# A change to a kernel

A Trainium2 kernel in raw Bass. Each change is traced through the code before it is run; then its result is given, and at the end why.

## The inputs

From the reference program:

~~~python
D_MODEL = 1024
BATCH = 1
SEQ = 1024
DEPTH = 2
GRID_W = 64
D_MIX = 1024
EPS = 1e-6
POOL_WIDTH = 256
POOL_WINDOWS = (2, 4, 8, 16)
POOL_GROUPS = 4
POOL_GDIM = POOL_WIDTH // POOL_GROUPS
ATTN_HEADS = 8
ATTN_KV_HEADS = 2
HEAD_DIM = 64
ATTN_GROUP = ATTN_HEADS // ATTN_KV_HEADS
ATTN_WIDTH = ATTN_HEADS * HEAD_DIM
KV_WIDTH = ATTN_KV_HEADS * HEAD_DIM
Q_BLOCK = 128
ROPE_THETA = 10000.0
GDN_HEADS = 4
GDN_DK = 64
GDN_DV = 64
GDN_QK_WIDTH = GDN_HEADS * GDN_DK
GDN_WIDTH = GDN_HEADS * GDN_DV
GDN_CONV = 5
GDN_CHUNK = 64
N_DIR = 2
D_FF = 2816
FFN_CONV = 3
IN_SIZES = (POOL_WIDTH, ATTN_WIDTH, KV_WIDTH, KV_WIDTH, GDN_QK_WIDTH, GDN_QK_WIDTH, GDN_WIDTH, GDN_WIDTH, N_DIR * GDN_HEADS, N_DIR * GDN_HEADS)
D_IN = sum(IN_SIZES)
kernel_name = "hybrid_pool_gqa_gdn_encoder"
_drawn_inputs = setup_inputs
def setup_inputs(seed: int = 0) -> dict:
    key = jax.random.key(seed)
    ks = jax.random.split(key, 20)
    f32 = jnp.float32
    nrm = lambda k, shape, scale: jax.random.normal(k, shape, f32) * scale
    x = jax.random.normal(ks[0], (BATCH, SEQ, D_MODEL), f32)
    pre_mix_norm = 1.0 + nrm(ks[1], (DEPTH, D_MODEL), 0.02)
    post_mix_norm = 1.0 + nrm(ks[2], (DEPTH, D_MODEL), 0.02)
    pre_ffn_norm = 1.0 + nrm(ks[3], (DEPTH, D_MODEL), 0.02)
    post_ffn_norm = 1.0 + nrm(ks[4], (DEPTH, D_MODEL), 0.02)
    w_in = nrm(ks[5], (DEPTH, D_MODEL, D_IN), D_MODEL ** -0.5)
    pool_w = nrm(ks[6], (DEPTH, POOL_GROUPS, POOL_GDIM, POOL_GDIM), POOL_GDIM ** -0.5)
    pool_scale = 1.0 + nrm(ks[7], (DEPTH, POOL_WIDTH), 0.1)
    q_norm = 1.0 + nrm(ks[8], (DEPTH, HEAD_DIM), 0.02)
    k_norm = 1.0 + nrm(ks[9], (DEPTH, HEAD_DIM), 0.02)
    gdn_conv = nrm(ks[10], (DEPTH, GDN_CONV, 2 * GDN_QK_WIDTH + GDN_WIDTH), GDN_CONV ** -0.5)
    gdn_a_log = jnp.log(jax.random.uniform(ks[11], (DEPTH, N_DIR, GDN_HEADS), f32, 1.0, 16.0))
    dt = jnp.exp(jax.random.uniform(ks[12], (DEPTH, N_DIR, GDN_HEADS), f32, jnp.log(0.001), jnp.log(0.1)))
    gdn_dt_bias = dt + jnp.log(-jnp.expm1(-dt))
    gdn_norm = 1.0 + nrm(ks[13], (DEPTH, GDN_DV), 0.02)
    w_out = nrm(ks[14], (DEPTH, D_MIX, D_MODEL), D_MIX ** -0.5)
    w_up = nrm(ks[15], (DEPTH, D_MODEL, 2 * D_FF), D_MODEL ** -0.5)
    ffn_conv = nrm(ks[16], (DEPTH, FFN_CONV, 2 * D_FF), FFN_CONV ** -0.5)
    w_down = nrm(ks[17], (DEPTH, D_FF, D_MODEL), D_FF ** -0.5)
    return {"x": x, "pre_mix_norm": pre_mix_norm, "post_mix_norm": post_mix_norm, "pre_ffn_norm": pre_ffn_norm, "post_ffn_norm": post_ffn_norm, "w_in": w_in, "pool_w": pool_w, "pool_scale": pool_scale, "q_norm": q_norm, "k_norm": k_norm, "gdn_conv": gdn_conv, "gdn_a_log": gdn_a_log, "gdn_dt_bias": gdn_dt_bias, "gdn_norm": gdn_norm, "w_out": w_out, "w_up": w_up, "ffn_conv": ffn_conv, "w_down": w_down}
def setup_inputs(seed=0):
    import zlib
    import numpy as np
    out = dict(_drawn_inputs(seed))
    spreads = {}
    factors = {'post_ffn_norm': 3.478, 'q_norm': 8.0, 'k_norm': 8.0, 'gdn_norm': 4.722}
    for name, (base, spread) in spreads.items():
        noise = np.random.default_rng([zlib.crc32(name.encode()), seed]).standard_normal(out[name].shape)
        drawn = base * np.exp(spread * noise) if base else spread * noise
        out[name] = __import__('jax').numpy.asarray(drawn.astype(out[name].dtype))
    for name, factor in factors.items():
        out[name] = (out[name] * factor).astype(out[name].dtype)
    return out
~~~

## The kernel

This version passes the check below. Parts that the changes do not touch are left out, as marked.

~~~python
from contextlib import ExitStack
import numpy as np
import concourse.bass as bass
from concourse import mybir
F32 = mybir.dt.float32
F32R = mybir.dt.float32r
ACT = mybir.ActivationFunctionType
ALU = mybir.AluOpType
AX = mybir.AxisListType
P = 128
DEPTH, T, D = 2, 1024, 1024
KT = D // P
HALF = T // 2
EPS = 1e-6
HD = 64
NQT = 4
NCH = 16
CH = 64
NDP = 4
FT = 22
PARTS = FT // 2
POOL_T, Q_T, K_T, V_T, GK_T, GQ_T, GV_T, Z_T = 0, 2, 6, 7, 8, 10, 12, 14
# ... lines 23 to 25 left out
MIX_T = 8
# ... lines 27 to 30 left out
RING = 3
# ... lines 32 to 36 left out
def _plan():
    uses, jobs, at = [0] * 4, [0] * 4, {}
    def add(name, pair, job, times=1):
        at[name] = (pair, uses[pair], jobs[pair])
# ... lines 41 to 46 left out
    def job(name):
        add(name, 2 + flip[0], True)
        flip[0] ^= 1
    for u in range(6, N_IN):
        add(("in", u), u % 2, False)
        for name in MIX_JOBS.get(u, []):
            job(name)
# ... lines 54 to 60 stand in the diff
        job(("gn", pr))
    for u in range(N_OUT):
        add(("out", u), u % 2, False)
# ... lines 64 to 71 left out
MIX_JOBS = {
    8: [("hn", 0)],
    9: [("hn", 1), ("hn", 2), "gp"],
    10: [("hn", 3), ("bc", 0), ("bc", 1)],
    11: [("hn", 4), ("bc", 2), ("bc", 3)],
    12: [("rope", 4), ("gram", 0), ("gram", 1)],
# ... lines 78 to 88 stand in the diff
    with ExitStack() as ctx:
        KB = 1024
        base = 1152
        R1, R2, R3, RW = base, base + 64 * KB, base + 128 * KB, base + 160 * KB
        RC = RW + 36 * KB
        cursor = [RC]
        def at(name, shape, dt, off):
            return nc.alloc_sbuf_tensor_at(name, shape, dt, offset=off)
        def small(name, shape, dt=F32):
            n = int(np.prod(shape[1:])) * 4
            off = cursor[0]
# ... lines 100 to 111 stand in the diff
        decayed = at("decayed", [P, NDP, CH], F32, R2 + 4 * KB * K_T + 2 * KB)
        v_new = at("v_new", [P, 2, NDP, CH], F32, R2 + 4 * KB * V_T)
        h = at("h", [P, KT, T], F32, R3)
        att = at("att", [P, NDP * NCH, CH], F32, R3)
        ng = at("ng", [P, NDP * NCH, CH], F32, R3 + 16 * KB)
        sys_ = at("sys", [P, CH, CH], F32, R3 + 16 * KB)
        tt = at("tt", [P, NDP * NCH, CH], F32, R3 + 16 * KB)
        of = at("of", [P, NDP, NCH, CH], F32, R3 + 16 * KB)
# ... lines 120 to 123 left out
        nsq, nacc, nrs, nxf = proj[:, 0:2, :], proj[:, 2, :], proj[:, 3, :], proj[:, 4:6, :]
# ... lines 125 to 136 left out
        ident, bones, perm = (cst[:, i * P:(i + 1) * P] for i in range(3))
        ones = cst[:, 3 * P:4 * P]
        selbc = cst[:, 4 * P:8 * P].rearrange("p (d m) -> p d m", d=NDP)
# ... lines 140 to 145 left out
        gb = small("gb", [P, T])
        gp = small("gp", [P, 8, NCH])
        glt = small("glt", [P, NCH, NDP])
        skb = small("skb", [P, NDP, NCH])
        skg = small("skg", [P, NDP, NCH])
        beta_i = small("beta_i", [P, CH])
        beta_n = small("beta_n", [P, CH])
        sneg = small("sneg", [P, 1])
# ... lines 154 to 165 stand in the diff
        assert cursor[0] <= 229368, cursor[0]
        ps = nc.alloc_psum_tensor("ps", [P, 8, HALF], F32)
        def sem(name):
            return ctx.enter_context(nc.semaphore(name))
# ... lines 170 to 176 left out
        unit_done = [sem(f"unit_done{s}") for s in range(RING)]
        pair_free = [sem(f"pair_free{q}") for q in range(4)]
# ... lines 179 to 184 stand in the diff
        sq_added = sem("sq_added")
        rs_ready = sem("rs_ready")
        xf_ready = sem("xf_ready")
# ... lines 188 to 214 left out
        t_back = sem("t_back")
# ... lines 216 to 227 left out
        y_ready = sem("y_ready")
        rinv_ready = sem("rinv_ready")
# ... lines 230 to 237 stand in the diff
        su_ready = sem("su_ready")
        st_ready = sem("st_ready")
        ot_ready = sem("ot_ready")
# ... lines 241 to 253 left out
        def pair_before(layer, name, extra=0):
            q, n, _ = USE[name]
            return pair_free[q], layer * PAIR_USES[q] + n + extra
        def job_at(layer, name, extra=0):
            q, _, n = USE[name]
            return job_done[q], layer * PAIR_JOBS[q] + n + extra + 1
        def pair_after(layer, name):
            return pair_before(layer, name, 1)
        def banks(name):
            q = USE[name][0]
            return ps[:, 2 * q:2 * q + 2, :].rearrange("p a t -> p (a t)")
        def bank(q, half):
# ... lines 266 to 271 stand in the diff
            return vec[:, bass.ds(V_FCONV + 3 * which * FT + 3 * f + tap, 1)]
        def down_jobs(layer, q, parts):
            return layer * PAIR_JOBS[q] + USE[("down", q - 2)][2] + 4 * parts
        def inst(dp, t):
            return dp * NCH + (t if dp < 2 else NCH - 1 - t)
        block = ctx.enter_context(nc.Block())
        @block.sync
        def _(sp):
# ... lines 280 to 289 left out
                sp.dma_start(stg[:, s, :], weights[bass.ds(row, 1)].rearrange("a p n -> (a p) n"))\
                  .then_inc(w_loaded[s], 16)
# ... lines 292 to 300 stand in the diff
                sp.dma_start(proj[:, 0:2, :], tables).then_inc(tab_in, 16)
                with sp.Fori(0, 4) as it:
# ... lines 303 to 307 left out
                for d in range(2):
                    sp.dma_start(b_dram[d], gb[32 * d:32 * d + 4, :]).then_inc(b_out, 16)
                sp.wait_ge(b_out, 32 * (layer + 1))
                sp.dma_start(beta_i[:], b_dram.rearrange("d r (c f) -> (d r c) f", f=CH)).then_inc(b_back, 16)
                for pr in range(2):
                    sp.wait_ge(*pair_after(layer, ("gram", pr)))
# ... lines 314 to 323 left out
                for d in range(2):
                    for e in range(2):
                        sp.dma_start(tt[64 * e:64 * e + 64, 32 * d:32 * d + 32, :],
                                     t_dram[d * 64 + e * 32:d * 64 + e * 32 + 32].rearrange("i p f -> p i f"))\
                          .then_inc(t_back, 16)
                sp.wait_ge(y_ready, 8 * (layer + 1))
# ... lines 330 to 332 left out
                sp.wait_ge(h_out, 32 * layer + 16)
# ... lines 334 to 340 stand in the diff
                    for j in range(RING):
                        load(layer, 1, 14 + j, it, RING)
                sp.wait_ge(h_out, 32 * layer + 32)
# ... lines 344 to 350 stand in the diff
        def _(pool):
# ... lines 352 to 356 left out
            def x_lo_tiles(layer, n, src):
                for k in range(1, KT, 2):
# ... lines 359 to 364 stand in the diff
                x_lo_tiles(layer, 0, lambda k: nxf[:, k % 2, :])
# ... lines 366 to 396 left out
                for gi in range(2):
# ... lines 398 to 413 left out
                    for r, S in ((slice(0, 64), B), (slice(64, P), A)):
# ... lines 415 to 420 left out
                        pool.tensor_tensor(S, S, edge[r, gi, 0:1].to_broadcast([64, T]), ALU.mult)
                        pool.drain()
# ... lines 423 to 428 stand in the diff
                for dp in range(NDP):
                    pool.tensor_tensor(kg[:, dp * NCH:(dp + 1) * NCH, :],
                                       proj[:, GK_T + dp % 2, :].rearrange("p (c f) -> p c f", f=CH),
# ... lines 432 to 434 left out
                    split_lo(layer, 1, u)
# ... lines 436 to 446 stand in the diff
                s, n = unit(stream, u, it, stride)
# ... lines 448 to 453 left out
            def square(layer, norm, k, src):
                act.wait_ge(sq_added, 32 * layer + 8 * norm + (k - 1 if norm or k >= 2 else 0))
                sq = late_work if norm == 3 else proj
# ... lines 457 to 463 stand in the diff
                act.wait_ge(s, v)
                act.activation(row, banks(name), ACT.Ln, scale=1.0 / D, bias=eps1[:, 0:1])\
                    .then_inc(pair_free[USE[name][0]], 1)
                act.drain()
                act.activation(row, row, ACT.Exp, scale=-0.5).then_inc(rs_ready, 1)
            def x_hi_norm(layer, sub):
                for k in range(KT):
                    act.wait_ge(xf_ready, 16 * layer + 8 * sub + k + 1)
# ... lines 472 to 474 left out
            with act.Fori(0, DEPTH) as layer:
# ... lines 476 to 590 left out
                vt = banks("vt").rearrange("p (a e f) -> p a e f", a=8, e=2)
                act.activation(va[:, :, 0, 0:HD], vt[:, :, 0, :], ACT.Copy)
# ... lines 593 to 598 stand in the diff
                    act.activation(prob[:, kt % 2, :], bank_pair(1 + kt % 2), ACT.Exp, scale=HD ** -0.5)\
                       .then_inc(prob_ready, 1)
                def first_of_next(n):
                    act.wait_ge(score_ready, 8 * n + 9)
                    act.wait_ge(pv_done, 8 * n + 7)
                    act.activation(prob[:, 0, :], bank_pair(1), ACT.Exp, scale=HD ** -0.5).then_inc(prob_ready, 1)
                def head(i, e, ahead):
# ... lines 606 to 619 left out
                    act.activation(rinv[r, :], rinv[r, :], ACT.Exp, scale=-1.0).then_inc(rinv_ready, 1)
# ... lines 621 to 627 left out
                for g in range(2):
                    s, v = job_at(layer, ("pool", g))
                    act.wait_ge(s, v)
                    act.activation(proj[:, POOL_T + g, :], banks(("pool", g)), ACT.Copy,
# ... lines 632 to 641 stand in the diff
                       .then_inc(pair_free[USE[("u", dp)][0]], 1)
# ... lines 643 to 645 left out
                for t in range(NCH):
# ... lines 647 to 661 stand in the diff
                    act.wait_ge(s, v)
                    r = of[:, 2 + g, :, :].rearrange("p c f -> p (c f)")
                    act.activation(r, banks(("gn", g)), ACT.Ln, scale=1.0 / HD, bias=eps1[:, 0:1])\
                       .then_inc(pair_free[USE[("gn", g)][0]], 1)
                    act.drain()
                    act.activation(r, r, ACT.Exp, scale=-0.5).then_inc(ors, 1)
                act.wait_ge(y_ready, 8 * (layer + 1))
# ... lines 669 to 672 left out
                for u in range(N_OUT):
# ... lines 674 to 678 left out
                    act.wait_ge(sq_added, 32 * layer + 8 + u - 1)
                    act.activation(nsq[:, u % 2, :], banks(("out", u)), ACT.Square).then_inc(sq_ready, 1)
# ... lines 681 to 716 left out
        def _(dve):
# ... lines 718 to 722 left out
            def wait_job(layer, name):
                dve.wait_ge(*job_at(layer, name))
            def norm_col(norm, k):
                return vec[:, V_NORM + 8 * norm + k:V_NORM + 8 * norm + k + 1]
            def add_squares(layer, norm, work):
                sq, acc = work[:, 0:2, :], work[:, 2, :]
                dve.wait_ge(sq_ready, 32 * layer + 8 * norm + 2)
                dve.tensor_tensor(acc, sq[:, 0, :], sq[:, 1, :], ALU.add).then_inc(sq_added, 2)
                for k in range(2, KT):
                    dve.drain()
                    dve.wait_ge(sq_ready, 32 * layer + 8 * norm + k + 1)
                    dve.tensor_tensor(acc, acc, sq[:, k % 2, :], ALU.add).then_inc(sq_added, 1)
# ... lines 735 to 738 left out
            def norm_x(layer, sub):
                dve.wait_ge(rs_ready, 4 * layer + 2 * sub + 1)
                for k in range(KT):
                    if k >= 2:
                        x_hi_before = 24 * layer + 16 * sub + k - 1
                        if k % 2 == 0:
                            x_lo_tile(layer, 2 * sub, k - 2, nxf[:, 0, :])
                            dve.drain()
# ... lines 747 to 752 stand in the diff
            def combine(layer, sub, rs):
                dve.wait_ge(rs_ready, 4 * layer + 2 * sub + 2)
                dve.wait_ge(h_back, 16 * (2 * layer + sub + 1))
# ... lines 756 to 773 stand in the diff
                    for j in range(RING):
# ... lines 775 to 778 left out
                        for n, tap in enumerate((0, 1, 3, 4)):
# ... lines 780 to 782 left out
                            ins = dve.scalar_tensor_tensor(tile[:, a:b], acc[:, a + tap - 2:b + tap - 2], w,
                                                           tile[:, a:b], ALU.mult, ALU.add)
                        ins.then_inc(pair_free[j], 1)
# ... lines 786 to 788 left out
                dve.tensor_scalar(u_, e_, 1.0, None, ALU.add).then_inc(gate_u, 1)
# ... lines 790 to 823 left out
                    tile, swapped = proj[:, HN_TILES[j], :], banks(("rope", j))
# ... lines 825 to 829 left out
                    dve.tensor_tensor(tile, tile, swapped, ALU.add).then_inc(free(("rope", j)), 1)
                def by_chunk(ap):
                    return ap.rearrange("p (c f) -> p c f", f=CH)
# ... lines 833 to 868 left out
                for pr in range(2):
                    dve.drain()
                    wait_job(layer, ("gram", pr))
                    for dp in (pr, 2 + pr):
                        i = slice(dp * NCH, (dp + 1) * NCH)
                        ins = dve.tensor_tensor(ng[:, i, :], by_chunk(banks(("gram", pr))), (ng if dp < 2 else att)[:, i, :], ALU.mult)
# ... lines 875 to 878 left out
                for pr in range(2):
                    wait_job(layer, ("kq", pr))
                    for dp in (pr, 2 + pr):
                        i = slice(dp * NCH, (dp + 1) * NCH)
                        ins = dve.tensor_tensor(att[:, i, :], by_chunk(banks(("kq", pr))), att[:, i, :], ALU.mult)
                    ins.then_inc(free(("kq", pr)), 1)
# ... lines 885 to 892 left out
                def q_lo_split(i, e, n):
                    r = slice(64 * e, 64 * e + 64)
# ... lines 895 to 905 stand in the diff
                                      mask8[0:8].unsqueeze(2).to_broadcast([8, 8, P]), ALU.mult).then_inc(mrow_ready, 1)
# ... lines 907 to 917 left out
                dve.tensor_copy(kb[64:72].rearrange("p e (a b) -> p (e a) b", b=P), ones[64:72, :].unsqueeze(1).to_broadcast([8, 16, P]))\
                   .then_inc(kv_ready, 1)
# ... lines 920 to 931 stand in the diff
                    dve.tensor_tensor(proj[r, bass.ds(Q_T + i, 1), :].rearrange("p a t -> p (a t)"),
# ... lines 933 to 958 stand in the diff
                dve.wait_ge(*pair_after(layer, ("u", NDP - 2)))
                dve.wait_ge(sc_exp, layer + 1)
                dve.memset(state[:, 0], 0.0).then_inc(st_ready, 1)
                for t in range(NCH):
# ... lines 963 to 966 left out
                    dve.tensor_tensor(v_new[:, t % 2], u_all[:, t], by_dp(0), ALU.subtract).then_inc(vnew_ready, 1)
                    if t < NCH - 1:
                        dve.wait_ge(su_ready, (NCH - 1) * layer + t + 1)
                        dve.tensor_tensor(state[:, (t + 1) % 2], decayed[:], by_dp(1), ALU.add).then_inc(st_ready, 1)
                dve.wait_ge(ot_out, NCH * (layer + 1))
                for gi in range(2):
                    dve.tensor_tensor(of[:, gi], of[:, gi], of[:, 2 + gi], ALU.add).then_inc(osum, 1)
                for k in (0, 2, 4):
                    x_lo_tile(layer, 1, k, proj[:, Y_TILES[k], :])
                for gi in range(2):
                    dve.wait_ge(ors, 2 * layer + gi + 1)
                    o = of[:, gi].rearrange("p c f -> p (c f)")
                    dve.scalar_tensor_tensor(o, o, vec[:, V_GN:V_GN + 1], of[:, 2 + gi].rearrange("p c f -> p (c f)"), ALU.mult, ALU.mult)
                    dve.drain()
                    dve.tensor_tensor(proj[:, Z_T + gi, :], proj[:, Z_T + gi, :], o, ALU.mult).then_inc(ygdn, 1)
# ... lines 982 to 988 stand in the diff
                def conv3(which, f, buf):
                    acc = bank_pair(which)
                    dve.scalar_tensor_tensor(buf[:, 1:T], acc[:, 0:T - 1], ffn_tap(f, which, 0), buf[:, 1:T], ALU.mult, ALU.add)
                    dve.drain()
                    dve.scalar_tensor_tensor(buf[:, 0:T - 1], acc[:, 1:T], ffn_tap(f, which, 2), buf[:, 0:T - 1], ALU.mult, ALU.add)\
                       .then_inc(pair_free[which], 1)
                def up_part(p, par, first=False):
                    for b in range(2):
# ... lines 997 to 1006 left out
                        dve.tensor_tensor(pr_[:, b, :], cg[:, b, :], cv[:, b, :], ALU.mult).then_inc(prod_done, 1)
# ... lines 1008 to 1028 left out
        def _(pe):
            def wait_free(layer, name, extra=0):
                pe.wait_ge(*pair_before(layer, name, extra))
# ... lines 1032 to 1056 left out
            def wide_job(layer, name, lhsT, rhs, owed_slot=None):
                wait_free(layer, name)
                q = USE[name][0]
                for half in range(2):
                    ins = pe.matmul(bank(q, half), lhsT, rhs[:, halves(half)], start=True, stop=True)
                    if half == 0 and owed_slot is not None:
                        ins.then_inc(unit_done[owed_slot], 1)
                ins.then_inc(job_done[q], 1)
            def per_head(products):
                for n, (lhsT, rhs, out, r) in enumerate(products):
                    if n == 0:
                        ins = pe.matmul(out[:], lhsT(2), rhs, start=True, stop=True)
                    else:
                        ins = pe.matmul(out[r], lhsT(1), rhs, start=True, stop=True)
                return ins
            def chunk_job(layer, name, operands, order=range(NCH)):
                wait_free(layer, name)
                q = USE[name][0]
                products = []
                for c in order:
                    for e in range(2):
                        r = slice(64 * e, 64 * e + 64)
# ... lines 1079 to 1091 stand in the diff
                    wait_free(layer, name)
                    q = USE[name][0]
                    for c in range(NCH):
                        for e in range(2):
                            ins = pe.matmul(bank(q, 0)[64 * e:64 * e + 64, 8 * c:8 * c + 8], gb[:, cols(c)], selt[:, e, :],
                                            start=True, stop=True)
                    ins.then_inc(job_done[q], 1)
                    return
                if name == "vt":
                    wait_free(layer, name)
                    q = USE[name][0]
                    pe.wait_ge(*pair_after(layer, ("in", IN_ORDER.index(V_T))))
                    for a in range(8):
                        ins = pe.matmul(bank(q, a // 4)[:, (a % 4) * P:(a % 4 + 1) * P], proj[:, V_T, a * P:(a + 1) * P], ident,
                                        start=True, stop=True)
                    ins.then_inc(job_done[q], 1)
                    return
                kind, j = name
                if kind == "hn":
                    pe.wait_ge(hsq_ready, 9 * layer + j + 1)
                    wide_job(layer, name, bones, wk[:, j % 3, :])
# ... lines 1113 to 1119 stand in the diff
                    chunk_job(layer, name, lambda r, c: (lambda n: proj[r, GK_T + j, cols(c, n)], proj[r, GK_T + j, cols(c)]))
                elif kind == "kq":
                    pe.wait_ge(hn_done, 9 * layer + 4)
                    chunk_job(layer, name, lambda r, c: (lambda n: proj[r, GK_T + j, cols(c, n)], proj[r, GQ_T + j, cols(c)]))
                elif kind in ("ktok", "vtok"):
                    t = (GK_T if kind == "ktok" else GV_T) + j
                    pe.wait_ge(silu_done, 6 * (layer + 1))
# ... lines 1127 to 1133 stand in the diff
                        project(layer, 0, j, j, it, RING, filling=0 if j == 0 else None)
                for u in range(6, N_IN):
# ... lines 1136 to 1142 stand in the diff
                    if pairs == 1 or qt >= 2:
                        pe.wait_ge(smax_used, 8 * n + qt - (pairs - 1))
                    for half in range(2):
                        ins = pe.matmul(bank(qt % pairs, half), qa[:, e, qt * P:(qt + 1) * P], ka[:, e, halves(half)], start=True, stop=True)
                    ins.then_inc(smax_ready, 1)
                def transpose_maxima(e, n):
                    pe.wait_ge(smax_used, 8 * n + 8)
                    pe.matmul(ps[0:8, 0, 0:P], nmax[:, e, :], ident, start=True, stop=True).then_inc(mt_ready, 1)
                def values(e, n, kt):
# ... lines 1152 to 1154 left out
                    for half in range(2):
                        ins = pe.matmul(bank(3, half), va[:, kt, e, :], prob[:, kt % 2, halves(half)], start=(kt == 0), stop=(kt == 7))
                    ins.then_inc(pv_done, 1)
# ... lines 1158 to 1182 left out
                pe.wait_ge(kv_ready, 2 * layer + 1)
                pe.wait_ge(*pair_after(layer, ("in", 15)))
# ... lines 1185 to 1195 stand in the diff
                with pe.Fori(0, NQT - 1) as i:
                    head(i, 0, False)
                    head(i, 1, False)
# ... lines 1199 to 1218 stand in the diff
                pairs = [(dp, slice(64 * e, 64 * e + 64), slice(dp * CH, (dp + 1) * CH)) for dp in range(NDP) for e in range(2)]
                for t in range(NCH):
                    if t >= 2:
                        pe.wait_ge(ot_out, NCH * layer + t - 1)
# ... lines 1223 to 1247 stand in the diff
                        wait_free(layer, "gate", f)
                        project(layer, 1, u + 2 * b, 0, it, stride, filling=2 if (stride == 0 and b == 0) else None,
# ... lines 1250 to 1252 left out
                def down(p, par, u, it=0, stride=0, owed=False):
# ... lines 1254 to 1257 left out
                    for m in range(KT):
# ... lines 1259 to 1261 left out
                        for b in range(2):
                            if m == 0 and b == 1:
                                wait_weights(layer, 1, u + 1, it, stride)
                            for n, (w, x) in enumerate(((wh, 0), (wh, 1), (wl, 0))):
                                for half in range(2):
                                    ins = pe.matmul(bank(q, half), w[:, (u + b) % RING, c], hid[:, 2 * par + b, x, halves(half)],
# ... lines 1268 to 1284 left out
    bones = (p[:, None] // HD == p[None, :] // HD).astype(np.float32)
    perm = (p[:, None] == (p ^ 16)[None, :]).astype(np.float32)
    ones = np.ones((P, P), np.float32)
    selbc = np.zeros((P, NDP, P), np.float32)
# ... lines 1289 to 1303 left out
    axis, half, n = f // 32, f // 16 % 2, f % 16
# ... lines 1305 to 1322 left out
        cols = np.full(64, -1)
# ... lines 1324 to 1340 left out
    cols = _in_columns()
# ... lines 1342 to 1354 left out
    order = [up[:, i] for i in (0, FT, 1, FT + 1)]
# ... lines 1356 to 1406 left out
~~~

## The check

Each version is built for the chip and then run in the instruction-level simulator with its race detector on. The run must end, and the outputs must be finite and agree with the reference within bounds. A version can fail by a data race, a semaphore race, a deadlock, NaN or inf, wrong values, a read of memory that it has not written, or a refusal by the build. The simulator fills memory that was never written with NaN and refuses most reads of bytes that still belong to an earlier tile. The race detector takes semaphore waits and drains, with what follows from them, as order. Queue order serves between TensorE's matmuls and transposes, except in the row-tile case below; on another engine it does not order a compute instruction's write after an earlier compute instruction's read, whatever the distance. It also counts as data races, when nothing orders them, two engines on one PSUM bank and 32-partition quadrant, reads included; two matmuls from different row tiles of one tiling mode into one bank and quadrant; and two Pool instructions in which different Q7 cores both read or both write the same 16 partitions, the cores being counted from each operand's start partition. A wait on an engine's compute instruction covers its earlier compute instructions. Most reads of SBUF or PSUM bytes last written under another tensor's name are refused, padding included.

## Change 1, to the kernel above

~~~diff
--- before.py
+++ after.py
@@ -54,7 +54,6 @@
     for g in range(2):
         job(("pool", g))
     for dp in range(NDP):
-        job(("egq", dp))
         job(("u", dp))
         job(("w", dp))
     for pr in range(2):
@@ -78,11 +77,13 @@
     13: [("hn", 5), ("hn", 6), ("kq", 0), ("kq", 1)],
     14: [("rope", 5), ("rope", 6), ("ktok", 0), ("ktok", 1), ("hn", 7)],
     15: [("rope", 7), ("hn", 8), ("vtok", 0), ("vtok", 1), ("rope", 8)],
-    16: ["vt"],
+    16: ["vt", ("egq", 0), ("egq", 1), ("egq", 2), ("egq", 3)],
 }
 USE, PAIR_USES, PAIR_JOBS = _plan()
 HN_TILES = [GK_T, GK_T + 1, GQ_T, GQ_T + 1, K_T, Q_T, Q_T + 1, Q_T + 2, Q_T + 3]
 CONST_COLS = 9 * P + 24
+H_POOL = [1, 3, 5]
+H_VECTOR = [k for k in range(KT) if k not in H_POOL]
 PADW = 16
 OWED_SLOT = (N_OUT + 3) % RING
 def build(nc, x_in, weights, vecs, pool_w, consts, tables, edges_in, out, h_dram, n_dram, t_dram, b_dram):
@@ -100,12 +101,12 @@
             cursor[0] += (n + 31) // 32 * 32
             return at(name, shape, dt, off)
         xs = at("xs", [P, 2, KT, T], F32R, R1)
-        qg = at("qg", [P, NDP * NCH, CH], F32, R1 + 48 * KB)
+        qg = at("qg", [P, NDP * NCH, CH], F32, R1 + 32 * KB)
         pad = at("pad", [P, 2, T + 2 * PADW], F32, R1)
         tr = at("tr", [P, CH, CH], F32, R1 + 16 * KB)
         u_all = at("u_all", [P, NCH, NDP, CH], F32, R1)
         wt = at("wt", [P, NDP * NCH, CH], F32, R1 + 16 * KB)
-        kg = at("kg", [P, NDP * NCH, CH], F32, R1 + 32 * KB)
+        kg = at("kg", [P, NDP * NCH, CH], F32, R1 + 48 * KB)
         proj = at("proj", [P, 16, T], F32, R2)
         hid = at("hid", [P, 4, 2, T], F32R, R2)
         state = at("state", [P, 2, NDP, CH], F32, R2 + 4 * KB * K_T)
@@ -154,12 +155,9 @@
         eps1 = small("eps1", [P, 1])
         eps64 = small("eps64", [P, 1])
         nmax = small("nmax", [P, 2, 8])
-        pad_at = cursor[0]
-        bv = small("bv", [P, T])
-        kbg = small("kbg", [P, T])
-        egq = small("egq", [P, T])
-        wk = at("wk", [P, 3, T], F32, pad_at)
-        ocp = kbg
+        opnd = small("opnd", [P, 3, T])
+        wk = opnd
+        ocp = opnd[:, 1, :]
         started = small("started", [P, 3])
         TMP = 600
         tmp = small("solve_tmp", [P, TMP])
@@ -179,6 +177,8 @@
         job_done = {2: sem("job_done2"), 3: sem("job_done3")}
         h_in = sem("h_in")
         h_tiles = sem("h_tiles")
+        h_pool = sem("h_pool")
+        mixed = sem("mixed")
         h_out = sem("h_out")
         h_back = sem("h_back")
         sq_ready = sem("sq_ready")
@@ -230,8 +230,7 @@
         sc_ready = sem("sc_ready")
         sc_exp = sem("sc_exp")
         qg_ready = sem("qg_ready")
-        bv_ready = sem("bv_ready")
-        kbg_ready = sem("kbg_ready")
+        opnd_ready = sem("opnd_ready")
         kg_ready = sem("kg_ready")
         ws_ready = sem("ws_ready")
         vnew_ready = sem("vnew_ready")
@@ -266,6 +265,14 @@
             return ps[:, 2 * q + half, :]
         def halves(half):
             return slice(half * HALF, (half + 1) * HALF)
+        def h_tile(subs, k):
+            if k in H_POOL:
+                return h_pool, len(H_POOL) * subs + H_POOL.index(k) + 1
+            return h_tiles, len(H_VECTOR) * subs + H_VECTOR.index(k) + 1
+        def cols(c, n=1):
+            return slice(c * CH, (c + n) * CH)
+        def flat(ap):
+            return ap.rearrange("p a f -> p (a f)")
         def bank_pair(q):
             return ps[:, 2 * q:2 * q + 2, :].rearrange("p a t -> p (a t)")
         def ffn_tap(f, which, tap):
@@ -292,9 +299,10 @@
             with sp.Fori(0, DEPTH) as layer:
                 for u in range(RING):
                     load(layer, 0, u)
-                sp.wait_ge(h_tiles, 16 * layer + KT)
+                sp.wait_ge(h_tiles, 10 * layer + 5)
                 sp.dma_start(vec[:], vecs[bass.ds(layer, 1)].rearrange("a p n -> (a p) n")).then_inc(vec_in, 16)
                 sp.dma_start(pw[:].rearrange("p a n -> p (a n)"), pool_w[bass.ds(layer, 1)].rearrange("a p n -> (a p) n")).then_inc(vec_in, 16)
+                sp.wait_ge(xf_ready, 16 * layer + 8)
                 sp.dma_start(h_dram, h[:]).then_inc(h_out, 16)
                 sp.wait_ge(x_lo_odd, 12 * layer + 4)
                 sp.wait_ge(x_lo_even, 12 * layer + 4)
@@ -334,7 +342,7 @@
                 sp.dma_start(h[:], h_dram).then_inc(h_back, 16)
                 for u in range(RING, 13):
                     load(layer, 1, u)
-                sp.wait_ge(h_tiles, 16 * layer + 2 * KT)
+                sp.wait_ge(xf_ready, 16 * layer + 16)
                 sp.dma_start(h_dram, h[:]).then_inc(h_out, 16)
                 load(layer, 1, 13)
                 with sp.Fori(0, (N_S2 - 14) // RING) as it:
@@ -344,7 +352,8 @@
                 sp.wait_ge(hid_lo, FT * layer + FT)
                 sp.wait_ge(hid_hi, FT * layer + FT)
                 sp.dma_start(h[:], h_dram).then_inc(h_back, 16)
-            sp.wait_ge(h_tiles, 16 * DEPTH + KT)
+            for k in H_VECTOR[-1], H_POOL[-1]:
+                sp.wait_ge(*h_tile(2 * DEPTH, k))
             sp.dma_start(out, h[:]).then_inc(out_done, 16)
             sp.wait_ge(out_done, 16)
         @block.gpsimd
@@ -359,6 +368,10 @@
                     pool.wait_ge(x_hi, 24 * layer + 8 * n + k + 1)
                     pool.tensor_tensor(xs[:, 1, k, :], src(k), xs[:, 0, k, :].bitcast(F32), ALU.subtract)\
                         .then_inc(x_lo_odd, 1)
+            def add_mixed(layer, sub):
+                for n, k in enumerate(H_POOL):
+                    pool.wait_ge(mixed, 3 * (2 * layer + sub) + n + 1)
+                    pool.tensor_tensor(h[:, k, :], h[:, k, :], proj[:, MIX_T + k, :], ALU.add).then_inc(h_pool, 1)
             with pool.Fori(0, DEPTH) as layer:
                 for u in range(2):
                     split_lo(layer, 0, u)
@@ -423,6 +436,7 @@
                         ins = pool.tensor_tensor(tile[r], S, tile[r], ALU.subtract)
                     ins.then_inc(pooled, 1)
                 pool.drain()
+                pool.wait_ge(y_ready, 8 * (layer + 1))
                 pool.wait_ge(sc_exp, layer + 1)
                 for pr in range(2):
                     pool.wait_ge(*pair_after(layer, ("ktok", pr)))
@@ -436,11 +450,13 @@
                 x_lo_tiles(layer, 1, lambda k: proj[:, Y_TILES[k], :])
                 for u in range(2, 10):
                     split_lo(layer, 1, u)
+                add_mixed(layer, 0)
                 x_lo_tiles(layer, 2, lambda k: nxf[:, k % 2, :])
                 split_lo(layer, 1, 10)
                 with pool.Fori(0, (N_S2 - 11) // RING) as it:
                     for j in range(RING):
                         split_lo(layer, 1, 11 + j, it, RING)
+                add_mixed(layer, 1)
         @block.scalar
         def _(act):
             def split_hi(layer, stream, u, it=0, stride=0):
@@ -457,7 +473,7 @@
                 act.activation(sq[:, k % 2, :], src, ACT.Square).then_inc(sq_ready, 1)
             def squares_of_h(layer, sub):
                 for k in range(KT):
-                    act.wait_ge(h_tiles, 16 * layer + 8 * sub + k + 1)
+                    act.wait_ge(*h_tile(2 * layer + sub, k))
                     square(layer, 2 * sub, k, h[:, k, :])
             def rsqrt_row(layer, name, row=nrs):
                 s, v = job_at(layer, name)
@@ -593,6 +609,11 @@
                 act.activation(va[:, :, 1, HD:P], vt[:, :, 1, :], ACT.Copy).then_inc(pair_free[USE["vt"][0]], 1)
                 for part in range(2):
                     q_hi_split(0, 1, part)
+                for dp in range(NDP):
+                    s, v = job_at(layer, ("egq", dp))
+                    act.wait_ge(s, v)
+                    act.activation(flat(qg[:, dp * NCH:(dp + 1) * NCH, :]), banks(("egq", dp)), ACT.Exp)\
+                       .then_inc(pair_free[USE[("egq", dp)][0]], 1)
                 def probabilities(n, kt):
                     act.wait_ge(score_ready, 8 * n + kt + 1)
                     act.wait_ge(pv_done, 8 * n + kt - 1 if kt else 8 * n)
@@ -632,10 +653,6 @@
                                    scale=vec[:, V_PSCALE + g:V_PSCALE + g + 1])\
                        .then_inc(pair_free[USE[("pool", g)][0]], 1)
                 for dp in range(NDP):
-                    s, v = job_at(layer, ("egq", dp))
-                    act.wait_ge(s, v)
-                    act.wait_ge(qg_ready, 4 * layer + dp)
-                    act.activation(egq[:], banks(("egq", dp)), ACT.Exp).then_inc(pair_free[USE[("egq", dp)][0]], 1)
                     s, v = job_at(layer, ("u", dp))
                     act.wait_ge(s, v)
                     act.activation(u_all[:, :, dp, :], banks(("u", dp)).rearrange("p (c f) -> p c f", f=CH), ACT.Copy)\
@@ -647,15 +664,14 @@
                     act.wait_ge(ot_ready, NCH * layer + t + 1)
                     for d, c in ((0, t), (1, NCH - 1 - t)):
                         ins = act.activation(of[:, 2 * d:2 * d + 2, c, :],
-                                             ps[:, 2 + t % 2, 128 * d:128 * d + 128].rearrange("p (a f) -> p a f", f=CH),
+                                             ps[:, 2 + 2 * (t % 2):4 + 2 * (t % 2), cols(d)],
                                              ACT.Copy)
                     ins.then_inc(ot_out, 1)
                 for u in range(2):
                     split_hi(layer, 1, u)
-                osq = (kbg, bv)
                 for g in range(2):
                     act.wait_ge(osum, 2 * layer + g + 1)
-                    act.activation(osq[g][:], of[:, g, :, :].rearrange("p c f -> p (c f)"), ACT.Square)\
+                    act.activation(opnd[:, g, :], of[:, g, :, :].rearrange("p c f -> p (c f)"), ACT.Square)\
                        .then_inc(osq_ready, 1)
                 for g in range(2):
                     s, v = job_at(layer, ("gn", g))
@@ -747,6 +763,8 @@
                         else:
                             dve.wait_ge(x_hi, x_hi_before)
                             dve.wait_ge(x_lo_odd, 12 * layer + 8 * sub + (k - 1) // 2)
+                    if k in H_POOL:
+                        dve.wait_ge(*h_tile(2 * layer + sub, k))
                     dve.scalar_tensor_tensor(nxf[:, k % 2, :], h[:, k, :], norm_col(2 * sub, k), nrs, ALU.mult, ALU.mult)\
                        .then_inc(xf_ready, 1)
                 x_lo_tile(layer, 2 * sub, KT - 2, nxf[:, 0, :])
@@ -756,18 +774,20 @@
                 for k in range(KT + 1):
                     if k < KT:
                         m = proj[:, MIX_T + k, :]
-                        dve.scalar_tensor_tensor(m, m, norm_col(2 * sub + 1, k), rs, ALU.mult, ALU.mult)
-                    dve.drain()
-                    if k > 0:
+                        ins = dve.scalar_tensor_tensor(m, m, norm_col(2 * sub + 1, k), rs, ALU.mult, ALU.mult)
+                        if k in H_POOL:
+                            ins.then_inc(mixed, 1)
+                    if k > 0 and k - 1 not in H_POOL:
+                        dve.drain()
                         dve.tensor_tensor(h[:, k - 1, :], h[:, k - 1, :], proj[:, MIX_T + k - 1, :], ALU.add)\
                            .then_inc(h_tiles, 1)
             dve.memset(eps1[:], EPS).then_inc(consts_made, 1)
             dve.memset(eps64[:], EPS * HD).then_inc(consts_made, 1)
             dve.wait_ge(consts_in, 32)
             dve.wait_ge(h_in, 16)
-            dve.memset(started[:, 0:1], 0.0).then_inc(h_tiles, KT)
+            dve.memset(started[:, 0:1], 0.0).then_inc(h_tiles, len(H_VECTOR))
+            dve.memset(started[:, 2:3], 0.0).then_inc(h_pool, len(H_POOL))
             with dve.Fori(0, DEPTH) as layer:
-                add_squares(layer, 0, proj)
                 dve.wait_ge(vec_in, 32 * (layer + 1))
                 norm_x(layer, 0)
                 with dve.Fori(0, 2) as it:
@@ -895,11 +915,13 @@
                     dve.wait_ge(q_hi, n + 1)
                     dve.tensor_tensor(qb[0:64, e, :], proj[r, bass.ds(Q_T + i, 1), :].rearrange("p a t -> p (a t)"),
                                       qa[r, e, :].bitcast(F32), ALU.subtract).then_inc(q_lo, 1)
-                def maxima(e, n, pairs=1):
-                    for qt in range(8):
+                def maxima(e, n, pairs=1, first=0, last=8):
+                    for qt in range(first, last):
                         b = 2 * (qt % pairs)
                         dve.wait_ge(smax_ready, 8 * n + qt + 1)
                         dve.reduce_max(nmax[:, e, qt:qt + 1], ps[:, b:b + 2, :], AX.XY, negate=True).then_inc(smax_used, 1)
+                    if last < 8:
+                        return
                     dve.wait_ge(mt_ready, n + 1)
                     dve.tensor_tensor(qb[64:72, e, :].rearrange("p (a b) -> p a b", b=P),
                                       ps[0:8, 0, 0:P].unsqueeze(1).to_broadcast([8, 8, P]),
@@ -920,12 +942,13 @@
                 def head(i, e, ahead):
                     n = 8 * layer + 2 * i + e
                     if ahead >= 1:
-                        maxima(1 - e, n + 1)
+                        maxima(1 - e, n + 1, first=2)
                     dve.drain()
                     dve.wait_ge(pv_done, 8 * n + 8)
                     dve.tensor_copy(ocp[:], bank_pair(3)).then_inc(o_copied, 1)
                     if ahead >= 2:
                         q_lo_split(i + 1, e, n + 2)
+                        maxima(e, n + 2, last=2)
                     r = slice(64 * e, 64 * e + 64)
                     dve.drain()
                     dve.wait_ge(rinv_ready, n + 1)
@@ -933,26 +956,36 @@
                                       ocp[r, :], rinv[r, :], ALU.mult).then_inc(y_ready, 1)
                 maxima(0, 8 * layer, pairs=2)
                 q_lo_split(0, 1, 8 * layer + 1)
+                maxima(1, 8 * layer + 1, last=2)
                 with dve.Fori(0, NQT - 1) as i:
                     head(i, 0, 2)
                     head(i, 1, 2)
                 head(NQT - 1, 0, 1)
                 head(NQT - 1, 1, 0)
+                dve.drain()
                 dve.wait_ge(pooled, 2 * (layer + 1))
-                for dp in range(NDP):
-                    pr = dp % 2
-                    dve.wait_ge(*pair_after(layer, ("egq", dp)))
-                    dve.tensor_tensor(qg[:, dp * NCH:(dp + 1) * NCH, :], by_chunk(proj[:, GQ_T + pr, :]), by_chunk(egq[:]), ALU.mult)\
-                       .then_inc(qg_ready, 1)
-                    if dp >= 1:
-                        wait_job(layer, ("w", dp - 1))
-                    dve.tensor_tensor(by_chunk(bv[:]), by_chunk(proj[:, GV_T + pr, :]),
-                                      gp[:, dp, :].unsqueeze(2).to_broadcast([P, NCH, CH]), ALU.mult).then_inc(bv_ready, 1)
-                    dve.tensor_tensor(by_chunk(kbg[:]), by_chunk(proj[:, GK_T + pr, :]),
-                                      skb[:, dp, :].unsqueeze(2).to_broadcast([P, NCH, CH]), ALU.mult).then_inc(kbg_ready, 1)
+                def operand(i):
+                    dp = i // 2
+                    src, by = ((GK_T, skb), (GV_T, gp))[i % 2 == 0]
+                    dve.tensor_tensor(by_chunk(opnd[:, i % 3, :]), by_chunk(proj[:, src + dp % 2, :]),
+                                      by[:, dp, :].unsqueeze(2).to_broadcast([P, NCH, CH]), ALU.mult).then_inc(opnd_ready, 1)
+                def w_out(dp):
                     wait_job(layer, ("w", dp))
                     dve.tensor_copy(wt[:, dp * NCH:(dp + 1) * NCH, :], by_chunk(banks(("w", dp))))\
                        .then_inc(free(("w", dp)), 1)
+                for i in range(2 * NDP):
+                    if i >= 3:
+                        if i % 2 == 0:
+                            w_out((i - 3) // 2)
+                        else:
+                            wait_job(layer, ("u", (i - 3) // 2))
+                    operand(i)
+                for dp in (2, 3):
+                    for half in range(2):
+                        k = 2 * (dp - 2) + half
+                        q = qg[:, k * NCH:(k + 1) * NCH, :]
+                        dve.tensor_tensor(q, by_chunk(proj[:, GQ_T + k % 2, :]), q, ALU.mult).then_inc(qg_ready, 1)
+                    w_out(dp)
                 def by_dp(b):
                     return ps[:, b, 0:NDP * CH].rearrange("p (a f) -> p a f", f=CH)
                 dve.wait_ge(*pair_after(layer, ("u", NDP - 1)))
@@ -982,7 +1015,6 @@
                 x_lo_tile(layer, 1, 6, proj[:, Y_TILES[6], :])
                 add_squares(layer, 1, proj)
                 combine(layer, 0, nrs)
-                add_squares(layer, 2, proj)
                 norm_x(layer, 1)
                 dve.wait_ge(h_out, 32 * layer + 32)
                 dve.memset(proj[:, MIX_T:MIX_T + KT, :], 0.0)
@@ -1079,13 +1111,19 @@
                         lhsT, rhs = operands(r, c)
                         products.append((lhsT, rhs, bank(q, c // 8)[:, (c % 8) * CH:(c % 8 + 1) * CH], r))
                 per_head(products).then_inc(job_done[q], 1)
-            def cols(c, n=1):
-                return slice(c * CH, (c + n) * CH)
-            def flat(ap):
-                return ap.rearrange("p a f -> p (a f)")
             def norm_sum(layer, name, norm, acc, owed_slot=None):
                 pe.wait_ge(sq_added, 32 * layer + 8 * norm + 8)
                 wide_job(layer, name, ones, acc, owed_slot)
+            def squares_sum(layer, name, norm):
+                wait_free(layer, name)
+                q = USE[name][0]
+                for k in range(KT):
+                    pe.wait_ge(sq_ready, 32 * layer + 8 * norm + k + 1)
+                    for half in range(2):
+                        ins = pe.matmul(bank(q, half), ones, proj[:, k % 2, halves(half)], start=(k == 0), stop=(k == KT - 1))
+                        if half == (k < KT - 1):
+                            ins.then_inc(sq_added, 1)
+                ins.then_inc(job_done[q], 1)
             def mix_job(layer, name):
                 if name == "gp":
                     pe.wait_ge(gates_done, layer + 1)
@@ -1113,7 +1151,7 @@
                 elif kind == "rope":
                     pe.wait_ge(hn_done, 9 * layer + j + 1)
                     wide_job(layer, name, perm, proj[:, HN_TILES[j], :])
-                elif kind == "bc":
+                elif kind in ("bc", "egq"):
                     wide_job(layer, name, selbc[:, j, :], gb)
                 elif kind == "gram":
                     pe.wait_ge(hn_done, 9 * layer + 2)
@@ -1127,7 +1165,7 @@
                     chunk_job(layer, name, lambda r, c: (lambda n: proj[r, t, cols(c, n)], ident[r, r]))
             pe.wait_ge(consts_in, 32)
             with pe.Fori(0, DEPTH) as layer:
-                norm_sum(layer, "norm0", 0, nacc)
+                squares_sum(layer, "norm0", 0)
                 with pe.Fori(0, 2) as it:
                     for j in range(RING):
                         wait_free(layer, ("in", j), it)
@@ -1136,7 +1174,8 @@
                     wait_free(layer, ("in", u))
                     project(layer, 0, u, u % 2)
                     for name in MIX_JOBS.get(u, []):
-                        mix_job(layer, name)
+                        if name[0] != "egq":
+                            mix_job(layer, name)
                 def raw_maxima(e, n, qt, pairs=1):
                     if qt == 0:
                         pe.wait_ge(q_hi, n + 1)
@@ -1185,11 +1224,12 @@
                 pe.wait_ge(*pair_after(layer, ("in", 16)))
                 for qt in range(8):
                     raw_maxima(0, 8 * layer, qt, pairs=2)
+                    if qt >= 4:
+                        mix_job(layer, ("egq", qt - 4))
                 transpose_maxima(0, 8 * layer)
                 pe.wait_ge(kv_ready, 2 * layer + 2)
-                pe.wait_ge(*pair_after(layer, "vt"))
-                pe.wait_ge(*pair_after(layer, ("rope", 8)))
-                pe.wait_ge(*pair_after(layer, ("vtok", 1)))
+                pe.wait_ge(*pair_after(layer, ("egq", 2)))
+                pe.wait_ge(*pair_after(layer, ("egq", 3)))
                 pe.wait_ge(q_lo, 8 * layer + 1)
                 pe.wait_ge(mrow_ready, 8 * layer + 1)
                 scores(0, 0)
@@ -1199,20 +1239,20 @@
                 head(NQT - 1, 0, False)
                 head(NQT - 1, 1, True)
                 pe.wait_ge(y_ready, 8 * (layer + 1))
-                pe.wait_ge(t_back, 64 * (layer + 1))
                 for g in range(2):
                     pe.wait_ge(vec_in, 32 * (layer + 1))
                     pe.wait_ge(pooled, 2 * layer + g + 1)
                     wide_job(layer, ("pool", g), pw[:, g, :], proj[:, POOL_T + g, :])
+                pe.wait_ge(t_back, 64 * (layer + 1))
                 for dp in range(NDP):
-                    d = dp // 2
-                    wide_job(layer, ("egq", dp), selbc[:, dp, :], gb)
-                    pe.wait_ge(bv_ready, NDP * layer + dp + 1)
+                    v, k = opnd[:, 2 * dp % 3, :], opnd[:, (2 * dp + 1) % 3, :]
+                    pe.wait_ge(opnd_ready, 8 * layer + 2 * dp + 1)
                     chunk_job(layer, ("u", dp), lambda r, t: (lambda n: flat(tt[r, inst(dp, t):inst(dp, t) + n, :]),
-                                                                bv[r, cols(inst(dp, t) % NCH)]),
-                              order=range(NCH) if d == 0 else range(NCH)[::-1])
-                    pe.wait_ge(kbg_ready, NDP * layer + dp + 1)
-                    chunk_job(layer, ("w", dp), lambda r, c: (lambda n: kbg[r, cols(c, n)], tt[r, dp * NCH + c, :]))
+                                                              v[r, cols(inst(dp, t) % NCH)]),
+                              order=range(NCH) if dp < 2 else range(NCH)[::-1])
+                    pe.wait_ge(opnd_ready, 8 * layer + 2 * dp + 2)
+                    chunk_job(layer, ("w", dp), lambda r, c: (lambda n: k[r, cols(c, n)], tt[r, dp * NCH + c, :]))
+                pe.wait_ge(*pair_after(layer, ("u", NDP - 1)))
                 pe.wait_ge(*pair_after(layer, ("w", NDP - 1)))
                 pe.wait_ge(kg_ready, NDP * (layer + 1))
                 pe.wait_ge(qg_ready, NDP * (layer + 1))
@@ -1223,25 +1263,32 @@
                     pe.wait_ge(st_ready, NCH * layer + t + 1)
                     per_head([(lambda n, dp=dp, r=r: flat(wt[r, inst(dp, t):inst(dp, t) + n, :]), state[r, t % 2, dp, :], ps[:, 0, c], r)
                               for dp, r, c in pairs]).then_inc(ws_ready, 1)
+                    def output(dp, r, of_state):
+                        o = ps[r, 2 + 2 * (t % 2) + dp % 2, cols(dp // 2)]
+                        if of_state:
+                            return pe.matmul(o, state[r, t % 2, dp, :], qg[r, inst(dp, t), :], start=True, stop=False)
+                        return pe.matmul(o, v_new[r, t % 2, dp, :], att[r, inst(dp, t), :], start=False, stop=True)
+                    for dp, r, c in pairs[:4]:
+                        output(dp, r, True)
                     pe.wait_ge(vnew_ready, NCH * layer + t + 1)
                     if t < NCH - 1:
                         per_head([(lambda n, dp=dp, r=r: flat(kg[r, inst(dp, t):inst(dp, t) + n, :]), v_new[r, t % 2, dp, :], ps[:, 1, c], r)
                                   for dp, r, c in pairs]).then_inc(su_ready, 1)
                     else:
                         pe.matmul(ps[:, 1, 0:CH], flat(kg[0:64, 0:2, :]), v_new[0:64, t % 2, 0, :], start=True, stop=True)
-                    for dp, r, c in pairs:
-                        pe.matmul(ps[r, 2 + t % 2, c], state[r, t % 2, dp, :], qg[r, inst(dp, t), :], start=True, stop=False)
-                        ins = pe.matmul(ps[r, 2 + t % 2, c], v_new[r, t % 2, dp, :], att[r, inst(dp, t), :], start=False, stop=True)
+                    for part, of_state in ((pairs[:4], False), (pairs[4:], True), (pairs[4:], False)):
+                        for dp, r, c in part:
+                            ins = output(dp, r, of_state)
                     ins.then_inc(ot_ready, 1)
                 for gi in range(2):
                     pe.wait_ge(osq_ready, 2 * layer + gi + 1)
-                    wide_job(layer, ("gn", gi), bones, (kbg, bv)[gi])
+                    wide_job(layer, ("gn", gi), bones, opnd[:, gi, :])
                 pe.wait_ge(ot_out, NCH * (layer + 1))
                 for u in range(N_OUT):
                     wait_free(layer, ("out", u))
                     project(layer, 1, u, u % 2, filling=1 if u == 0 else None)
                 norm_sum(layer, "comb0", 1, nacc)
-                norm_sum(layer, "norm1", 2, nacc)
+                squares_sum(layer, "norm1", 2)
                 def up_part(p, u, it=0, stride=0, owed=False, last_owes=False):
                     for b in range(2):
                         f = 2 * p + b
~~~

### Trace

1. Hunks in order.
- Plan: the `egq` jobs move behind "vt".
- `qg` and `kg` swap places: `qg` at R1+32K, `kg` at R1+48K.
- `bv`, `kbg`, `egq` and `wk` merge into `opnd`; `ocp` is slot 1.
- New semaphores `h_pool`, `mixed`, `opnd_ready`; new helper `h_tile`.
- SP: new waits for the `vec`/`pw` loads, the `h` spills and the final store.
- Pool: `add_mixed` for tiles 1, 3, 5; a `y_ready` wait before `kg`.
- ACT: Exp of `egq` into `qg` before attention; new scan-output banks; `osq` in `opnd`.
- DVE: `combine` skips tiles 1, 3, 5; two `add_squares` go; `maxima` is split; an operand ring.
- PE: `squares_sum`, `egq` among the raw maxima, new waits, regrouped scan outputs in banks 2 to 5.

2. Counts of `h`. `H_VECTOR` = [0,2,4,6,7]. The opening memsets give `h_tiles` 5 and `h_pool` 3; each `combine` adds 5 and each `add_mixed` 3. `h_tile(subs, 7)` = 5·subs+5 and `h_tile(subs, 5)` = 3·subs+3; the final waits at subs = 4 are 25 and 15, the totals. `mixed` gets 3 per `combine`; Pool waits 1..3, 4..6, up to 12. The counts agree.

3. Is the DVE add still ordered after its scale? For k−1 outside `H_POOL`, a drain follows scale k and precedes the add of k−1; at k = 8 the drain covers scale 7. Pool reads `m` after `mixed`, and `combine` waited on `h_back` before that scale, so Pool's access to `h` follows the reload.

4. The `vec` reload waits `h_tiles >= 10*layer+5`, reached by the add of tile 7, which follows all eight scales that read `norm_col`. The spill waits `xf_ready` 16·layer+8 or +16; `norm_x` waits `h_tile` for k = 1, 3, 5, which chains Pool's adds in front. The DVE tiles: norm 1 reads `h` after `rs_ready`, which descends from ACT squares that waited on `h_tiles`. The memset of the MIX tiles follows `h_out`, hence Pool's reads too. Closed.

5. `squares_sum`. For k < 7, `half == True` puts the increment on half 1; for k = 7 it sits on half 0, and half 1 carries `job_done`. That is 8 increments, matching the 2+6 of `add_squares`. ACT's square k waits base+k−1: square 2 needs PE's k = 0, both halves read; square 7 needs k = 5. The eighth count leaves half 1 of tile 7 (`proj[:,1]`) unread, but norm 1's square 1 waits base+8 after ACT has long passed `job_at("norm0")`. In norm 2, square 0 waits 15 and square 1 waits 16, both DVE counts already met. PE's first increment for norm 2 follows `norm_sum("comb0")`, which waits 16, so producers never interleave. The two halves accumulate in different banks, each opened at k = 0.

6. Pairs of the jobs. Four jobs move from after the pool jobs to before them, an even number, so parity holds: `egq` 0/2 share one pair and 1/3 the other; the u jobs all fall on one pair and the w jobs on the other. With `pairs=2` the raw maxima use pairs 0 and 1, `egq` pairs 2 and 3. Does `egq` 1 block? It needs "vt" or `vtok`/`rope` freed, and ACT frees "vt" before its Exp loop. `q_hi_split(0, 1, part)` precedes that loop; its body is left out. PE waits for `egq` 2 and 3 before `scores`, which covers the three removed waits, each being an earlier use of those pairs.

7. Who else uses R1+32K..48K when ACT writes `qg`? It is `xs[:, 1, 0:4]`, read by the last in-projection. The Exp waits on `job_done` of a later matmul, which covers those reads. `pad` (about 8 KiB at R1) and `tr` (16K..32K) lie below. The places of `qa`, `qb`, `ka`, `kb`, `va`, `prob` are left out. The swap, with `kg` now held until `y_ready`, keeps R1+48K free during attention of `qg` and `kg`. All 64 chunks of `qg` are written under that name before DVE reads them; the order runs Exp, `pair_free`, PE scores, attention, DVE.

8. Split `maxima`. DVE runs maxima(0, n0), then head n0+1 tiles 0 and 1, before head n0. PE must issue those two raw maxima without needing `o_copied` or later DVE work; `head` on PE is left out. In trip (i=0,e=0): tiles 2..7 of head 1, copy, `q_lo_split` for head 2, tiles 0,1 of head 2, then the `y` multiply. `head(3,0,1)` finishes head 7, whose first two tiles came from `head(2,1,2)`. Every head gets 8 counts in order. The waits are the same as before, made earlier; a cycle would need PE or ACT to wait on `y_ready` of head n before head n+2's maxima, and no printed line does. `nmax[:, e, 0:2]` is rewritten after the transpose of head n was waited on through `mt_ready`.

9. Operand ring. i even takes `(GV_T, gp)`, i odd `(GK_T, skb)`; slot i%3 matches PE's 2dp%3 and (2dp+1)%3. Operand 3 (slot 0) waits u0, operand 4 follows `w_out(0)`, 5 waits u1, 6 follows `w_out(1)`, 7 waits u2: each waits for the reader of operand i−3. Operand 1 overwrites `ocp` after the added drain. PE's w1 needs w0's pair, freed at i = 4; w3 needs `w_out(2)`, which needs operand 5 and `w_out(1)`. No cycle. `wt` over `tr` is written after w0, which follows `t_back`. The `osq` writes follow `osum`, long after w3.

10. Scan outputs. Step t writes bank 2+2(t%2)+dp%2, columns 64·(dp//2), partitions r. First group: dp 0 and 1 in separate banks, e in separate quadrants, so four open groups never share a bank and quadrant. The Trainium skill, PSUM — Partial Sum Buffer, says a first matmul clears bits only in its own bank and quadrants; the matmuls between target banks 0 and 1. The dp 2, 3 groups open after dp 0, 1 have closed. Row tile 0 writes partitions 0–63 and row tile 64 writes 64–127, so no bank and quadrant sees both tiles. ACT reads `[P, 2, 64]` from the two banks as dp = 2d, 2d+1, matching `of[:, 2d:2d+2]`. Reuse at t ≥ 2 waits `ot_out` t−1, the copy of t−2. Banks 4–5 at t = 1 and the old pairs are freed by the waits on u3 and w3. The `gn` jobs follow `osq_ready`, after all `ot_out`.

11. Inserted matmuls sit between the `ws` products in bank 0 and DVE's read of bank 0; they touch neither. `kg` after `y_ready` cannot stall PE's pool jobs, since `pooled` is incremented earlier.

12. No fault follows from the printed lines. The riskiest new accesses are the early `qg` write, closed by `job_at(layer, ("egq", dp))`, and the split accumulation groups, closed by the bank choice `dp % 2`. The unprinted attention layout and PE `head` leave room for a race or deadlock. A pass is forecast.

Verdict before the run: it passes the check (chance of passing: 62 in 100).

### Result

The version passed the check.

## Why change 1 passed

A near version failed with a data race:

~~~text
PsumBankConflict: PSUM bank conflict (core 0): PE WRITE(ps) and the earlier Activation READ(ps) both use PSUM bank 2, partitions 0-31, and nothing orders them: the earlier instruction is Activation instruction #220 and engine PE is only synchronized with Activation instructions through #217.
Prior Instruction I-1908 : ACT Activation wait:S[ot_ready]>=R[Activation_tmp_1268] out=[dt.float32@of_66_set:[[4096, 128], [1024, 2], [1, 64]]] in=[dt.float32@ps_set+1024:[[4096, 128], [512, 2], [1, 64]], 0, 1, 0] func=ActivationFunctionType.Copy 
[cut]
~~~

From that version to this one (the hunks that bear on the fault; 4 others are left out):

~~~diff
--- before.py
+++ after.py
@@ -666,5 +665,5 @@
                     for d, c in ((0, t), (1, NCH - 1 - t)):
                         ins = act.activation(of[:, 2 * d:2 * d + 2, c, :],
-                                             ps[:, 2 + 2 * d:4 + 2 * d, (t % 2) * CH:(t % 2 + 1) * CH],
+                                             ps[:, 2 + 2 * (t % 2):4 + 2 * (t % 2), cols(d)],
                                              ACT.Copy)
                     ins.then_inc(ot_out, 1)
@@ -1265,7 +1264,11 @@
                     per_head([(lambda n, dp=dp, r=r: flat(wt[r, inst(dp, t):inst(dp, t) + n, :]), state[r, t % 2, dp, :], ps[:, 0, c], r)
                               for dp, r, c in pairs]).then_inc(ws_ready, 1)
-                    o = slice((t % 2) * CH, (t % 2 + 1) * CH)
-                    for dp, r, c in pairs:
-                        pe.matmul(ps[r, 2 + dp, o], state[r, t % 2, dp, :], qg[r, inst(dp, t), :], start=True, stop=False)
+                    def output(dp, r, of_state):
+                        o = ps[r, 2 + 2 * (t % 2) + dp % 2, cols(dp // 2)]
+                        if of_state:
+                            return pe.matmul(o, state[r, t % 2, dp, :], qg[r, inst(dp, t), :], start=True, stop=False)
+                        return pe.matmul(o, v_new[r, t % 2, dp, :], att[r, inst(dp, t), :], start=False, stop=True)
+                    for dp, r, c in pairs[:4]:
+                        output(dp, r, True)
                     pe.wait_ge(vnew_ready, NCH * layer + t + 1)
                     if t < NCH - 1:
@@ -1274,6 +1277,7 @@
                     else:
                         pe.matmul(ps[:, 1, 0:CH], flat(kg[0:64, 0:2, :]), v_new[0:64, t % 2, 0, :], start=True, stop=True)
-                    for dp, r, c in pairs:
-                        ins = pe.matmul(ps[r, 2 + dp, o], v_new[r, t % 2, dp, :], att[r, inst(dp, t), :], start=False, stop=True)
+                    for part, of_state in ((pairs[:4], False), (pairs[4:], True), (pairs[4:], False)):
+                        for dp, r, c in part:
+                            ins = output(dp, r, of_state)
                     ins.then_inc(ot_ready, 1)
                 for gi in range(2):
~~~

The most fragile place is the double buffering of the scan outputs in PSUM. For ACT's copies, PE step t ≥ 2 waits only `pe.wait_ge(ot_out, NCH * layer + t - 1)`, which covers the copy of step t−2, so the writes of step t+1 can overlap ACT's copy of step t. The line `ps[r, 2 + 2 * (t % 2) + dp % 2, cols(dp // 2)]` puts even steps in banks 2 and 3 and odd steps in banks 4 and 5, and ACT reads the same pair.

The near version wrote `ps[r, 2 + dp, o]` and alternated only the 64 columns, so every step used banks 2 to 5. Its message names ACT's copy I-1908, at `ps_set+1024` (bank 2, columns 0 to 63), against a PE write to bank 2, partitions 0-31, likely the next step's `state` by `qg` matmul. The rule is in the message and in the Trainium skill, PSUM — Partial Sum Buffer: two engines on one bank and quadrant collide even at disjoint columns. The same page explains the regrouping: two `dp` now share a bank, so `pairs[4:]` opens only after `pairs[:4]` has closed. The passing kernel before the change was protected by `2 + t % 2`. Not run on a chip.

The trace in hindsight. Step 10 decided it, through bank parity and the `ot_out` wait. Step 12 credited "the bank choice `dp % 2`"; the term that the near version lacked is `2 * (t % 2)`.

Step 5 says "the eighth count leaves half 1 of tile 7 … unread, but norm 1's square 1 waits base+8". ACT's wait in the `out` loop, `32 * layer + 8 + u - 1`, gives base+8 for u = 1 and base+7 for u = 0, so that stands. Step 10's "the matmuls between target banks 0 and 1" is inexact: the `ws` products in bank 0 come before the groups open, and only the matmuls into bank 1 fall between; its conclusion holds.

Steps 6, 7 and 8 rested on left-out lines (`q_hi_split`, the attention buffers' places, PE's `head`); step 7's "keeps R1+48K free during attention" was a guess. The pass settles these doubts for the simulator only.

To carry over. When a PSUM result that one engine reads while TensorE writes the next step is laid out anew, check that the step parity selects the bank and not only the columns, and that accumulation groups sharing a bank and quadrant are not open together.
